# A change to a kernel

A Trainium2 kernel in Tile. Each change is traced through the code before it is run; then its result is given, and at the end why.

## The inputs

From the reference program:

~~~python
D_MODEL = 1024
BATCH = 1
SEQ = 2048
DEPTH = 1
CONV_WIDTH = D_MODEL
CONV_KERNEL = 31
HEAD_DIM = 64
N_Q_HEADS = 16
N_KV_HEADS = 4
GROUP = N_Q_HEADS // N_KV_HEADS
ATTN_WIDTH = N_Q_HEADS * HEAD_DIM
KV_WIDTH = N_KV_HEADS * HEAD_DIM
WINDOW = 128
BLOCK = 128
ROPE_THETA = 10000.0
RMS_EPS = 1e-5
LN_EPS = 1e-5
N_BRANCHES = 2
SECTION_WIDTHS = (
    2 * CONV_WIDTH,
    CONV_WIDTH,
    ATTN_WIDTH,
    KV_WIDTH,
    KV_WIDTH,
    ATTN_WIDTH,
    N_BRANCHES * D_MODEL,
)
SPLIT_POINTS = tuple(int(v) for v in np.cumsum(SECTION_WIDTHS)[:-1])
IN_WIDTH = sum(SECTION_WIDTHS)
kernel_name = "hybrid_conformer_conv_swa_sink_gated_block"
_drawn_inputs = setup_inputs
def setup_inputs(seed: int = 0) -> dict:
    key = jax.random.key(seed)
    ks = jax.random.split(key, 13)
    f32 = jnp.float32
    x = jax.random.normal(ks[0], (BATCH, SEQ, D_MODEL), f32)
    norm_g = 1.0 + 0.02 * jax.random.normal(ks[1], (DEPTH, D_MODEL), f32)
    w_in = jax.random.normal(ks[2], (DEPTH, D_MODEL, IN_WIDTH), f32) * D_MODEL ** -0.5
    conv_dw_w = jax.random.normal(ks[3], (DEPTH, CONV_KERNEL, CONV_WIDTH), f32) * CONV_KERNEL ** -0.5
    conv_dw_b = 0.02 * jax.random.normal(ks[4], (DEPTH, CONV_WIDTH), f32)
    conv_ln_g = 1.0 + 0.02 * jax.random.normal(ks[5], (DEPTH, CONV_WIDTH), f32)
    conv_ln_b = 0.02 * jax.random.normal(ks[6], (DEPTH, CONV_WIDTH), f32)
    w_conv_out = jax.random.normal(ks[7], (DEPTH, CONV_WIDTH, D_MODEL), f32) * CONV_WIDTH ** -0.5
    attn_sinks = 0.5 * jax.random.normal(ks[8], (DEPTH, N_Q_HEADS), f32)
    w_attn_out = jax.random.normal(ks[9], (DEPTH, ATTN_WIDTH, D_MODEL), f32) * ATTN_WIDTH ** -0.5
    w_out = jax.random.normal(ks[10], (DEPTH, D_MODEL, D_MODEL), f32) * D_MODEL ** -0.5
    final_norm_g = 1.0 + 0.02 * jax.random.normal(ks[11], (D_MODEL,), f32)
    return {"x": x, "norm_g": norm_g, "w_in": w_in, "conv_dw_w": conv_dw_w,
            "conv_dw_b": conv_dw_b, "conv_ln_g": conv_ln_g, "conv_ln_b": conv_ln_b,
            "w_conv_out": w_conv_out, "attn_sinks": attn_sinks, "w_attn_out": w_attn_out,
            "w_out": w_out, "final_norm_g": final_norm_g}
def setup_inputs(seed=0):
    import zlib
    import numpy as np
    out = dict(_drawn_inputs(seed))
    spreads = {}
    factors = {'norm_g': 8.0,
     'conv_dw_b': 25.215,
     'conv_ln_g': 108.55,
     'conv_ln_b': 106.38,
     'attn_sinks': 200.0,
     'final_norm_g': 22.616}
    for name, (base, spread) in spreads.items():
        noise = np.random.default_rng([zlib.crc32(name.encode()), seed]).standard_normal(out[name].shape)
        drawn = base * np.exp(spread * noise) if base else spread * noise
        out[name] = __import__('jax').numpy.asarray(drawn.astype(out[name].dtype))
    for name, factor in factors.items():
        out[name] = (out[name] * factor).astype(out[name].dtype)
    return out
~~~

## The kernel

This version passes the check below. Parts that the changes do not touch are left out, as marked.

~~~python
from collections import deque
from contextlib import ExitStack
from itertools import cycle
import numpy as np
import concourse.bass as bass
import concourse.tile as tile
from concourse import mybir
from concourse._compat import with_exitstack
from concourse.masks import make_identity
F32 = mybir.dt.float32
F32R = mybir.dt.float32r
I32 = mybir.dt.int32
AF = mybir.ActivationFunctionType
ALU = mybir.AluOpType
AX = mybir.AxisListType
P = 128
S = 2048
D = 1024
KC = D // P
T = 1024
NSWEEP = S // T
NB = T // P
TH = 512
TAPS = 31
HALO = TAPS - 1
HD = 64
NH = 16
NKV = 4
GQ = NH // NKV
C_GLU_A, C_GLU_B, C_CGATE, C_Q, C_K, C_V, C_AGATE, C_MC, C_MA = (
    0, 1024, 2048, 3072, 4096, 4352, 4608, 5632, 6656)
HH = HD // 2
E_Q, E_K = 3072 // P, 4096 // P
NR = TAPS + 3
EPS = 1e-5
NEG = -1e30
MM_US = 0.2275
LN_LAT = (14.0, 24.0)
LN_EVERY = 1.6
GLU_AFTER = (0, 6, 12, 16, 19, 22, 25, 28)
ROPE_EVERY = 3.2
CONV_EVERY = 2.4
ATT_EVERY = 13.8
LAT = (19.0, 16.0)
PRIO = 60
SCALE = HD ** -0.5
@with_exitstack
def hybrid_block(ctx: ExitStack, tc: tile.TileContext, x, xt, par_d, w_in, w_conv, sinks, w_attn, w_out,
# ... lines 49 to 51 left out
    const = ctx.enter_context(tc.tile_pool(name="const", bufs=1))
    slots = ctx.enter_context(tc.tile_pool(name="slots", bufs=1))
    stage = ctx.enter_context(tc.tile_pool(name="stage", bufs=4))
    work = ctx.enter_context(tc.tile_pool(name="work", bufs=2))
    mm_ps = ctx.enter_context(tc.tile_pool(name="mm_ps", bufs=3, space=bass.MemoryType.PSUM))
    tp_ps = ctx.enter_context(tc.tile_pool(name="tp_ps", bufs=3, space=bass.MemoryType.PSUM))
    cv_ps = ctx.enter_context(tc.tile_pool(name="cv_ps", bufs=1, space=bass.MemoryType.PSUM))
    dram = ctx.enter_context(tc.tile_pool(name="dram", bufs=1, space=bass.MemoryType.DRAM))
    x2, out2 = x[0], out[0]
    wout = w_out[0].rearrange("(k p) e -> p k e", p=P)
    def f(ap):
        return ap.bitcast(F32)
    H = [f"h{i}" for i in range(16)]
    A = [f"a{i}" for i in range(16)]
    C = [f"c{i}" for i in range(8)]
    X = [f"x{i}" for i in range(3)]
    WIDE = {"c6", "c7", "a14"}
    def slot(tag, shape, dt, name):
        n = int(np.prod(shape[1:]))
        full = 1024 + P if tag in WIDE else 1024
        t = slots.tile([P, full], dt, tag=tag, name=name)
        v = t[:, 0:n]
        if len(shape) == 3:
            v = v.rearrange("p (a b) -> p a b", b=shape[2])
        elif len(shape) == 4:
            v = v.rearrange("p (a b c) -> p a b c", b=shape[2], c=shape[3])
        return v
    def t2k(name, dt=F32):
        return work.tile([P, TH], dt, tag="t2k", name=name, bufs=5)
    rot = {}
    def next_of(key, tags):
        rot.setdefault(key, cycle(range(len(tags))))
        return tags[next(rot[key])]
    gn = const.tile([P, KC, 1], F32, name="gn")
    par = const.tile([P, KC, NR], F32, name="par")
    def load_gn():
        nc.sync.dma_start(out=gn, in_=par_d[:, 0:KC].unsqueeze(2))
    def load_par():
        nc.sync.dma_start(out=par, in_=par_d[:, KC:].rearrange("p (c j) -> p c j", j=NR))
    ident_r = const.tile([P, P], F32R, name="ident_r")
# ... lines 92 to 97 left out
    ones = const.tile([P, P], F32R, name="ones")
    dve.tensor_copy(out=ones, in_=ones_0)
    causal = const.tile([P, P], F32, name="causal")
# ... lines 101 to 103 left out
    tri = const.tile([P, HD], F32, name="tri")
# ... lines 105 to 107 left out
    tri_i = tri.bitcast(I32).unsqueeze(1).broadcast_to([P, 2, HD])
    eps = const.tile([P, 2], F32, name="eps_t")
# ... lines 110 to 112 left out
    sink_bc = const.tile([P, NH], F32, name="sink_bc")
    def load_sinks():
        for u in range(2):
            nc.sync.dma_start(out=sink_bc[u * HD:(u + 1) * HD], in_=sinks[u].partition_broadcast(HD))
    def tap(c, j):
        return par[:, c, j:j + 1]
    g_norm = gn
    def cbias(c):
        return par[:, c, TAPS:TAPS + 1]
    def lng(c):
        return par[:, c, TAPS + 1:TAPS + 2]
    def lnb(c):
        return par[:, c, TAPS + 2:TAPS + 3]
    glu_halo = const.tile([P, KC, HALO], F32, name="glu_halo")
    dve.memset(glu_halo, 0.0)
    spill = {n: dram.tile([NSWEEP * KC, P, T], F32, name=f"d_{n}")
             for n in ("ag", "cg", "ma", "mc")}
    d_q = dram.tile([P, 2, 2, S // HD, 2, P], F32, name="d_q")
    d_k = dram.tile([P, 2, 2, S // HD, 2, HD], F32, name="d_k")
    d_a = dram.tile([NSWEEP * NKV, P, 2, 2, T], F32, name="d_a")
    d_v = dram.tile([S // P, P, 2, NKV, P], F32, name="d_v")
    v_halo = const.tile([P, NKV, 2, HD], F32R, name="v_halo")
    v_last = const.tile([P, 2, P], F32, name="v_last")
    dve.memset(v_last, 0.0)
    class Line:
# ... lines 138 to 143 left out
        def spend(self, us):
            self.t += us
            if self.soon:
                self.soon.popleft()()
            while True:
                if self.bg and self.bg_t <= self.t:
                    self.bg.popleft()()
                    self.bg_t += self.every
                    continue
                if not self.bg:
                    self.bg_t = max(self.bg_t, self.t)
                due = sorted((c for c in self.late if c[0] <= self.t), key=lambda c: c[0])
                for c in due:
                    if c[2]():
                        self.late.remove(c)
                        self.step(c[1], c[2])
                        break
                else:
                    return
        def step(self, chain, ok):
            with tc.high_priority(offset=20 * PRIO):
                got = next(chain, None)
            if got is not None:
                self.t += got[0]
                self.late.append((self.t + got[1], chain, ok))
        def start(self, chain, ok=lambda: True):
            self.step(chain, ok)
        def after(self, us, chain, ok):
            self.late.append((self.t + us, chain, ok))
        def finish_bg(self):
            for ops in (self.soon, self.bg):
                while ops:
                    ops.popleft()()
        def finish(self):
            self.finish_bg()
            while self.late:
                self.t = max(self.t, min(c[0] for c in self.late))
                self.spend(0.1)
        def until(self, ok):
            while not ok():
                if self.bg:
                    self.bg.popleft()()
                else:
                    self.t = max(self.t, min(c[0] for c in self.late))
                    self.spend(0.1)
        def run(self, items):
            held = None
            for item in items:
                item[0]()
                if held is not None:
                    for us in held[1]():
                        self.spend(us)
                held = item
            for us in held[1]():
                self.spend(us)
            self.finish()
    line = Line()
    n_w = 84
    d_lo = dram.tile([n_w, 2, P, 4, P], F32, name="d_lo")
    lo_at, lo_stored = {}, set()
    def split_lo(out_, full, hi, eng):
        eng.tensor_tensor(out=out_, in0=full, in1=f(hi), op=ALU.subtract)
    def load_w(src, name, home=None, steps=None):
        parts = []
        at = lo_at.setdefault((src.tensor.name, src.offset), len(lo_at))
        def part(kh):
            if home is None:
                raw = stage.tile([P, 4, P], F32, tag="raw", name=f"raw_{name}{kh}")
                hi = stage.tile([P, 4, P], F32R, tag="whi", name=f"whi_{name}{kh}")
                lo = stage.tile([P, 4, P], F32R, tag="wlo", name=f"wlo_{name}{kh}")
            else:
                raw, hi, lo = (home[i][:, kh] for i in range(3))
            nc.sync.dma_start(out=raw, in_=src[:, 4 * kh:4 * kh + 4, :])
            act.copy(hi, raw)
            if (at, kh) in lo_stored:
                nc.sync.dma_start(out=f(lo), in_=d_lo[at, kh])
            else:
                split_lo(lo, raw, hi, dve if steps is not None else pool)
            parts.append((hi, lo))
        for kh in range(2):
            if steps is None:
                part(kh)
            else:
                steps.append(lambda kh=kh: part(kh))
        def keep(kh):
            if (at, kh) not in lo_stored:
                lo_stored.add((at, kh))
                nc.sync.dma_start(out=d_lo[at, kh], in_=f(parts[kh][1]))
        return lambda k: (parts[k // 4][0][:, k % 4, :], parts[k // 4][1][:, k % 4, :]), keep
    def product(ps, w, r, k, order=(0, 1, 2)):
        parts = ((w[0], r[:, 0, :]), (w[0], r[:, 1, :]), (w[1], r[:, 0, :]))
        for i, (a, b) in enumerate(parts[n] for n in order):
            pe.matmul(out=ps, lhsT=a, rhs=b, start=(k == 0 and i == 0), stop=(k == KC - 1 and i == 2))
    def small_bank(name):
        return tp_ps.tile([P, 4, P], F32, tag="tp", name=name).rearrange("p a b -> p (a b)")
    def project(src, rhs, name, evac, halves=(0, 1), small=False):
        got = {}
        def prefetch():
            got["w"] = load_w(src, name)
        def blocks():
            for half in halves:
                if small:
                    ps = small_bank(f"mm_{name}{half}")
                else:
                    ps = mm_ps.tile([P, TH], F32, tag="mm", name=f"mm_{name}{half}")
# ... lines 249 to 256 left out
        return prefetch, blocks, (src, name, evac)
    def front():
        return tc.high_priority(offset=20 * PRIO)
    def put_split(dst, src32, lo_eng):
        act.copy(dst[:, 0, :], src32)
        split_lo(dst[:, 1, :], src32, dst[:, 0, :], lo_eng)
    def make_tiles(tags, half, name):
        return [slot(tags[half * 8 + k], [P, 2, TH], F32R, f"{name}{half}_{k}") for k in range(KC)]
    raw_tags = cycle(("raw", "whi", "wlo"))
    def raw_tile(name):
        return stage.tile([P, TH], F32, tag=next(raw_tags), name=name)
    def load_x(s, half, k, to):
        nc.sync.dma_start(out=to, in_=xt[2 * s + half, k])
    def row_square(x, out_, ss):
        act.activation(out=out_, in_=x, func=AF.Square, accum_out=ss)
    def norm_chain(ss, bank, rs, wait, name):
        rt = work.tile([P, 2, 4], F32, tag="rt", name=f"{name}rt")
        act.activation(out=rt[:, 0], in_=ss, func=AF.Sqrt, bias=eps, scale=1.0 / D)
        dve.reciprocal(out=rt[:, 1], in_=rt[:, 0])
# ... lines 276 to 279 left out
        hi, lo = (t2k(f"{name}{p}", F32R) for p in "hl")
# ... lines 281 to 284 left out
        for i, part in enumerate((hi, lo)):
            pe.matmul(out=ms, lhsT=ones, rhs=part, start=(i == 0), stop=(i == 1))
        act.activation(out=rs, in_=ms, func=AF.Copy, scale=float(D))
        yield 2 * MM_US, 0.0
    def scaled_split(dst, src, k):
        act.activation(out=dst[:, 0, :], in_=src, func=AF.Copy, scale=g_norm[:, k, :])
        dve.scalar_tensor_tensor(out=dst[:, 1, :], in0=src, scalar=g_norm[:, k, :], in1=f(dst[:, 0, :]),
                                 op0=ALU.mult, op1=ALU.subtract)
    def put_h(dst, src, rs, k):
        dve.tensor_tensor(out=src, in0=src, in1=rs, op=ALU.mult)
        scaled_split(dst, src, k)
# ... lines 296 to 298 left out
    def opening(items):
        parts = [it[2] for it in items]
        names = [A[0:4], A[14:16] + X[1:3]]
        raw = []
# ... lines 303 to 307 left out
        rows = [[slot(t, [P, D], F32, f"row_{t}") for t in tags]
                for tags in (H[8:12], H[12:14] + H[6:8])]
        rs = slot(X[0], [P, 2, TH], F32, "rs0")
        ss = work.tile([P, 2, 4], F32, tag="ss0", name="ss0", bufs=1)
        acc = cv_ps.tile([P, T], F32, tag="acc", name="rs_bc")
        ws, steps = [], []
        for i, (src, name, _) in enumerate(parts[:4]):
# ... lines 315 to 319 left out
        def prefetch():
            steps[0][0]()
            load_gn()
            for k in range(KC):
                load_x(0, 0, k, raw[0][k])
                for at, i, kh in ((0, 1, 0), (3, 0, 1), (4, 1, 1)):
                    if k == at:
                        steps[i][kh]()
# ... lines 328 to 340 left out
        def leave(i, half, ps):
            with tc.high_priority(offset=PRIO):
                t = t2k(f"un{i}_{half}")
                dve.tensor_tensor(out=t, in0=ps, in1=rs[:, half], op=ALU.mult)
                parts[i][2](half, t)
        ps = {}
        def squares(half):
            for j in range(4):
                row_square(rows[half][j], rows[half][j], ss[:, half, j:j + 1])
        def first_blocks():
            for half in range(2):
                for i in range(2):
                    name = f"mm_{parts[i][1]}0{half}"
                    ps[i, half] = (small_bank(name) if half and i else
                                   mm_ps.tile([P, TH], F32, tag="mm", name=name))
                for k in range(KC):
                    scaled_split(u[half][k], raw[half][k], k)
                    for i in range(2):
                        product(ps[i, half], ws[i][0](k), u[half][k], k, (0, 2, 1))
                        yield 3 * MM_US
            squares(0)
        def spread(half):
            chain = norm_chain(ss[:, half], lambda: acc[:, half * TH:(half + 1) * TH], rs[:, half], 0.0, f"n{half}")
            with tc.high_priority(offset=2 * PRIO):
                us = sum(c[0] for c in chain)
            for i in range(2):
                leave(i, half, ps[i, half])
            return us
        def later(i, half):
            def blocks():
                name = f"mm_{parts[i][1]}0{half}"
                b = small_bank(name) if half == 0 else mm_ps.tile([P, TH], F32, tag="mm", name=name)
# ... lines 373 to 397 left out
        yield prefetch2, later(2, 0)
        yield (lambda: None), later(3, 0)
        yield (lambda: None), later(2, 1)
        yield (lambda: None), later(3, 1)
        yield (lambda: None), later(4, 0)
        yield (lambda: None), later(4, 1)
    def program():
        for s in range(NSWEEP):
            yield from sweep(s)
    def sweep(s):
        AT, HT = a_tags[s], h_tags[s]
        hT = ht if s == 0 else list(ht)
        def h_rhs(k, half):
            return hT[half][k]
        glu_slot = [C[7], C[6], AT[14], C[7], C[6], AT[14], C[7], AT[14]]
        glu, cv, acc, conv_done = {}, {}, {}, []
        conv_sum = []
        def conv_ops(c):
            ops = []
            def first():
                acc[c] = cv_ps.tile([P, T], F32, tag="acc", name=f"acc{s}_{c}")
                dve.tensor_scalar(out=acc[c], in0=glu[c][:, 0:T], scalar1=tap(c, 0), scalar2=cbias(c),
                                  op0=ALU.mult, op1=ALU.add)
            def nxt(j):
                to = acc[c]
                if j == TAPS - 1:
                    to = cv[c] = slot(C[c], [P, T], F32, f"cv{s}_{c}")
                dve.scalar_tensor_tensor(out=to, in0=glu[c][:, j:j + T], scalar=tap(c, j),
                                         in1=acc[c], op0=ALU.mult, op1=ALU.add)
                if j == TAPS - 1:
                    if not conv_done:
                        conv_sum.append(work.tile([P, T], F32, tag="ln0", name=f"csum{s}", bufs=1))
                        pool.tensor_copy(out=conv_sum[0], in_=cv[c])
                    else:
                        pool.tensor_tensor(out=conv_sum[0], in0=conv_sum[0], in1=cv[c], op=ALU.add)
                    conv_done.append(c)
                    if len(conv_done) == KC:
                        line.start(ln_chain())
            ops.append(first)
            for j in range(1, TAPS):
                ops.append(lambda j=j: nxt(j))
            return ops
        def glu_items(c):
            def ev_b(half, ps):
                if half == 0:
                    glu[c] = slot(glu_slot[c], [P, HALO + T], F32, f"glu{s}_{c}")
                    pool.tensor_copy(out=glu[c][:, 0:HALO], in_=glu_halo[:, c, :])
                o = HALO + half * TH
                act.activation(out=glu[c][:, o:o + TH], in_=ps, func=AF.Sigmoid)
            def ev_a(half, ps):
                g = glu[c][:, HALO + half * TH:HALO + (half + 1) * TH]
                dve.tensor_tensor(out=g, in0=ps, in1=g, op=ALU.mult)
                if half == 1:
                    if s + 1 < NSWEEP:
                        pool.tensor_copy(out=glu_halo[:, c, :], in_=glu[c][:, T:T + HALO])
                    line.bg.extend(conv_ops(c))
            return [project(w_in[C_GLU_B // P + c], h_rhs, f"gb{s}_{c}", ev_b),
                    project(w_in[C_GLU_A // P + c], h_rhs, f"ga{s}_{c}", ev_a)]
        stored = set()
        def gate_item(kind, col, func, e):
            def ev(half, ps):
                g = t2k(f"{kind}{s}_{e}_{half}")
                if func is None:
                    act.copy(g, ps)
                else:
                    act.activation(out=g, in_=ps, func=func)
                def store():
                    nc.sync.dma_start(out=spill[kind][s * KC + e, :, half * TH:(half + 1) * TH], in_=g)
                    if half == 1:
                        stored.add((kind, e))
                line.soon.append(store)
            return project(w_in[col // P + e], h_rhs, f"{kind}{s}_{e}", ev)
        def load_gate(kind, func, e, half):
            g = t2k(f"l{kind}{s}_{e}_{half}")
            nc.sync.dma_start(out=g, in_=spill[kind][s * KC + e, :, half * TH:(half + 1) * TH])
            act.activation(out=g, in_=g, func=func)
            return g
        cs = {}
        def load_rope(half):
            cs[half] = slot(AT[11 + half], [P, 2, TH], F32, f"cs{s}_{half}")
            t0 = s * T + half * TH
            nc.sync.dma_start(out=cs[half], in_=rope_t[:, :, t0:t0 + TH])
        def rope_items(name, e, store):
            first = {}
            def ev_a(half, ps):
                t = first[half] = slot(AT[4 + half], [P, 2, TH], F32, f"ra{s}_{name}_{half}")
                dve.tensor_tensor(out=t[:, 0, :], in0=ps, in1=cs[half][:, 0, :], op=ALU.mult)
                dve.tensor_tensor(out=t[:, 1, :], in0=ps, in1=cs[half][:, 1, :], op=ALU.mult)
            def ev_b(half, ps):
                a = first[half]
                b = slot(next_of("rb", [AT[6], AT[13]]), [P, 2, TH], F32, f"rb{s}_{name}_{half}")
                dve.tensor_tensor(out=b[:, 1, :], in0=ps, in1=cs[half][:, 1, :], op=ALU.mult)
                dve.tensor_tensor(out=b[:, 0, :], in0=ps, in1=cs[half][:, 0, :], op=ALU.mult)
                pool.tensor_tensor(out=a[:, 0, :], in0=a[:, 0, :], in1=b[:, 1, :], op=ALU.subtract)
                pool.tensor_tensor(out=a[:, 1, :], in0=a[:, 1, :], in1=b[:, 0, :], op=ALU.add)
                for i in range(2):
                    store(i, half, a[:, i, :])
            return [project(w_in[e], h_rhs, f"{name}a{s}", ev_a),
                    project(w_in[e + 1], h_rhs, f"{name}b{s}", ev_b)]
        def store_k(i, half, src):
            hl = slot(next_of("hl", AT[7:11]), [P, NB, 2, HD], F32R, f"hlk{s}_{half}_{i}")
            src = src.rearrange("p (b t) -> p b t", t=HD)
            act.copy(hl[:, :, 0], src)
            split_lo(hl[:, :, 1], src, hl[:, :, 0], dve)
            b0 = 2 * s * NB + half * NB
            for a in range(2):
                nc.sync.dma_start(out=d_k[:, a, i, b0:b0 + NB], in_=f(hl))
        pair, pend, draining = {}, deque(), [False]
        def drain():
            draining[0] = True
            yield 0.0, 4.0
            while pend:
                line.soon.append(pend.popleft())
                yield 0.0, 2.0
            draining[0] = False
        def flush():
            for ops in (line.soon, pend):
                while ops:
                    ops.popleft()()
        def store_q(r):
            def store(i, half, src):
                n = 2 * i + half
                if r % 2 == 0:
                    flush()
                    pair[n] = [slot(tags[n], [P, NB, 2, HD], F32R, f"hq{s}_{r}_{n}_{tags[n]}")
                               for tags in (AT[7:11], C[2:6])]
                hi, lo = (t[:, :, r % 2, :] for t in pair[n])
                src = src.rearrange("p (b t) -> p b t", t=HD)
                act.activation(out=hi, in_=src, func=AF.Copy, scale=SCALE)
                dve.scalar_tensor_tensor(out=lo, in0=src, scalar=SCALE, in1=f(hi), op0=ALU.mult,
                                         op1=ALU.subtract)
                if r % 2:
                    b0 = s * 2 * NB + NB * half
                    idle = not draining[0]
                    for a in range(2):
                        pend.append(lambda a=a: nc.sync.dma_start(
                            out=d_q[:, a, i, b0:b0 + NB, r // 2, :],
                            in_=f(pair[n][a]).rearrange("p b h t -> p b (h t)")))
                    if idle:
                        line.start(drain())
            return store
        vt, vg = {}, {}
        def v_item(i):
            def chain(half, vs):
                yield 0.0, 7.0
                tp = tp_ps.tile([P, 4, P], F32, tag="tp", name=f"tpv{s}_{i}_{half}")
# ... lines 544 to 557 left out
                for j in range(2):
# ... lines 559 to 564 left out
                    split_lo(lo, part, hi, dve)
                    nc.sync.dma_start(out=d_v[b0 + 2 * j:b0 + 2 * j + 2, :, 0, g2].rearrange("b p g d -> p b g d"),
                                      in_=f(vt[bp][:, :, g2]))
                nc.sync.dma_start(out=d_v[b0:b0 + 4, :, 1, g2].rearrange("b p g d -> p b g d"), in_=f(vd))
                yield 0.44, 0.0
            def ev(half, ps):
                vs = ps
                if not (s == 0 and i == 0):
                    vs = t2k(f"vs{s}_{i}_{half}")
                    act.copy(vs, ps)
                line.start(chain(half, vs))
            return project(w_in[C_V // P + i], h_rhs, f"v{i}{s}", ev)
        def v_of(g, b):
            if b < 0:
                return v_halo[:, g]
            return vt[b // 2][:, b % 2, g, :]
        def load_v(n):
            g, b0 = n // 2, s * NB + 4 * (n % 2)
            mix, da, db = (t[:, n % 2] for t in vg[0])
            low, high = slice(0, HD), slice(HD, P)
            n0 = 1 if b0 == 0 else 0
            if n0:
                dve.memset(f(mix[low, 0]), 0.0)
            def load(to, rows, kind, blk):
                nc.sync.dma_start(out=f(to), in_=d_v[blk, rows, kind, g].rearrange("b p d -> p b d"))
            load(mix[low, n0:], high, 0, slice(b0 + n0 - 1, b0 + 3))
            blk = slice(b0, b0 + 4)
            load(mix[high], low, 0, blk)
            for at in (low, high):
                load(da[at], low, 1, blk)
                load(db[at], high, 1, blk)
        done, qk = {}, {}
        def load_qk(n):
            if n >= NKV * NB:
                return
            g, b = divmod(n, NB)
            blk = s * NB + b
            t = slot(next_of("qk", AT[11:13]), [P, 2, 4 * P], F32R, f"qk{s}_{n}")
            q, k = t[:, 0, :].rearrange("p (b t) -> p b t", t=P), t[:, 1, :].rearrange("p (b a t) -> p b a t", a=2, t=HD)
            qk[n] = (q, k)
            fs = slice(g * HH, (g + 1) * HH)
            nc.sync.dma_start(out=f(q), in_=d_q[fs, :, :, 2 * blk:2 * blk + 2].rearrange("p a i b h t -> (p a i) (b h) t"))
            b0 = 2 * max(blk - 1, 0)
            nb = 2 * blk + 2 - b0
            nc.sync.dma_start(out=f(k[:, 4 - nb:]), in_=d_k[fs, :, :, b0:b0 + nb].rearrange("p a i b c t -> (p a i) b c t"))
        begun = set()
        def reload(n):
            load_v(n)
            return
            yield
        def prepare_attention():
            flush()
            load_qk(0)
            vg[0] = [slot(X[i], [P, 2, 4, P], F32R, f"v{'mab'[i]}{s}") for i in range(3)]
            for n in range(2):
                load_v(n)
            return
            yield
        def attention(n):
            g, b = divmod(n, NB)
            begun.add(n)
            u = f"{s}_{g}_{b}"
            blk = s * NB + b
            first = blk == 0
            q, k = qk.pop(n)
            load_qk(n + 1)
            scs = []
            for qh in range(2):
                scs.append(tp_ps.tile([P, 2, 2 * P], F32, tag="tp", name=f"sc{u}_{qh}"))
                c0 = (P - HD * qh) if first else 0
                for hp in range(2):
                    w = q[:, 2 * qh + hp, :]
                    for j in range(2):
                        pe.matmul(out=scs[qh][:, hp, c0:3 * HD], lhsT=w,
                                  rhs=k[:, qh + c0 // HD:qh + 3, j, :], start=(j == 0), stop=(j == 1))
            ss = slot(next_of("ss", AT[4:7] + AT[13:14]), [P, 1024], F32, f"ss{u}")
            sx = ss[:, 0:4 * (P + 4)].rearrange("p (h q) -> p h q", q=P + 4)
            sb, ext = sx[:, :, 0:P], sx[:, :, 0:P + 1]
            oT = ss[:, 768:1024].rearrange("p (a q) -> p a q", q=P)
            pool.tensor_copy(out=sx[:, :, P], in_=sink_bc[:, g * GQ:(g + 1) * GQ])
            if first:
                pool.memset(sb, NEG)
            with front():
                for qh, sc in enumerate(scs):
                    part = sb[:, 2 * qh:2 * qh + 2, :]
                    if not first:
                        act.copy(part, sc[:, :, 0:P])
                    elif qh:
                        act.copy(part[:, :, HD:], sc[:, :, HD:P])
                    dve.copy_predicated(out=part[:, :, 0:HD], mask=tri_i, data=sc[:, :, P:3 * HD])
            st = work.tile([P, 3, GQ], F32, tag="st", name=f"st{u}", bufs=4)
            ngm, den, rinv = (st[:, i, :] for i in range(3))
            dve.tensor_reduce(out=ngm, in_=ext, axis=AX.X, op=ALU.max, negate=True)
            for h in range(GQ):
                act.activation(out=ext[:, h, :], in_=ext[:, h, :], func=AF.Exp, bias=ngm[:, h:h + 1],
                               accum_out=den[:, h:h + 1])
            dve.reciprocal(out=rinv, in_=den)
            for h in range(GQ):
                act.activation(out=sb[:, h, :], in_=sb[:, h, :], func=AF.Copy, scale=rinv[:, h:h + 1])
            yield 0.90, LAT[0]
            tpp = tp_ps.tile([P, GQ, P], F32, tag="tp", name=f"tpp{u}")
            for h in range(GQ):
                pe.transpose(out=tpp[:, h, :], in_=sb[:, h, :], identity=ident)
            e2 = slice(s * KC + 2 * g, s * KC + 2 * g + 2)
            qs = slice(b * P, (b + 1) * P)
            pcg = slot(next_of("pc", AT[9:11]), [P, 1024], F32R, f"pc{u}")
            pc, ga = pcg[:, 0:TH], f(pcg[:, TH:TH + 2 * P]).rearrange("p (a q) -> p a q", q=P)
            nc.sync.dma_start(out=ga, in_=spill["ag"][e2, :, qs].rearrange("c p q -> p c q"))
            pt = slot(next_of("pt", AT[7:9]), [P, 2, TH], F32R, f"pt{u}")
            flat = tpp.rearrange("p h q -> p (h q)")
            with front():
                act.copy(pt[:, 0], flat)
                split_lo(pt[:, 1], flat, pt[:, 0], dve)
            for a in range(2):
                at = slice(a * HD, (a + 1) * HD)
                pool.affine_select(out=pc[at], in_=f(pt[0:HD, a]), pattern=[[0, 2 * GQ], [1, HD]],
                                   compare_op=ALU.is_ge, fill=0.0, base=0, channel_multiplier=-1)
            yield 0.44, LAT[1]
            ov = tp_ps.tile([P, TH], F32, tag="tp", name=f"ov{u}")
            mix, da, db = (t[:, n // 4 % 2, b % 4, :] for t in vg[0])
            for qh in range(2):
                cols = slice(qh * 2 * P, (qh + 1) * 2 * P)
                seq = [] if first and not qh else [((v_of(g, b - 1), mix)[qh], pt[:, a, cols]) for a in range(2)]
                seq.append(((da, db)[qh], pc[:, cols]))
                for i, (vv, pp) in enumerate(seq):
                    pe.matmul(out=ov[:, cols], lhsT=vv, rhs=pp, start=(i == 0), stop=(i == len(seq) - 1))
            if n % 4 == 3 and n // 4 + 2 < 2 * NKV:
                line.after(4.0, reload(n // 4 + 2), lambda: True)
            ovp = ov.rearrange("p (q i r t) -> p i r q t", q=2, i=2, r=2)
            rows = ((slice(0, HD), slice(HD, P)), (slice(HD, P), slice(0, HD)))
            to = [oT[own].rearrange("p i (q t) -> p i q t", t=HD) for own, _ in rows]
            with front():
                for r in range(2):
                    act.copy(to[r], ovp[rows[r][1], :, r])
                for r in range(2):
                    dve.tensor_tensor(out=to[r], in0=ovp[rows[r][0], :, r], in1=to[r], op=ALU.add)
            dve.tensor_tensor(out=oT, in0=oT, in1=ga, op=ALU.mult)
            hl = sb.rearrange("p (l c) q -> p l c q", c=2)
            act.copy(hl[:, 0].bitcast(F32R), oT)
            split_lo(hl[:, 1].bitcast(F32R), oT, hl[:, 0], dve)
            if n == NKV * NB - 1 and s + 1 < NSWEEP:
                pool.tensor_copy(out=v_halo, in_=f(vt[NB // 2 - 1][:, 1]).rearrange(
                    "p g (a d) -> p g a d", d=HD))
            yield 0.72, 4.0
            def store():
                nc.sync.dma_start(out=d_a[s * NKV + g, :, :, :, qs], in_=hl)
                done[n] = True
            line.soon.append(store)
        def start_attention():
            line.after(10.0, prepare_attention(), lambda: True)
            for n in range(NKV * NB):
                line.after(22.0 + n * ATT_EVERY, attention(n),
                           lambda n=n: (n > 0 or 0 in qk or 0 in begun) and (n not in begun or ("ag", 2 * (n // NB) + 1) in stored))
            line.every = CONV_EVERY
            start_tail()
        ln = {}
        def ln_parts(src, name):
            parts = []
            for half in range(2):
                full = src[:, half * TH:(half + 1) * TH]
                hi, lo = (t2k(f"{name}{p}{s}_{half}", F32R) for p in "hl")
                act.copy(hi, full)
                split_lo(lo, full, hi, dve)
                parts.append((hi, lo))
            return parts
        def ln_stats(parts, name):
            st = []
            for half in range(2):
                st.append(mm_ps.tile([P, TH], F32, tag="mm", name=f"{name}{s}_{half}"))
                for i in range(2):
                    pe.matmul(out=st[half], lhsT=ones, rhs=parts[half][i], start=(i == 0), stop=(i == 1))
            return st
        def ln_center(c):
            dve.tensor_tensor(out=cv[c], in0=cv[c], in1=ln["mu"], op=ALU.subtract)
            if c == 0:
                ln["v"] = work.tile([P, T], F32, tag="ln0", name=f"vsum{s}", bufs=1)
            for half in range(2):
                hs = slice(half * TH, (half + 1) * TH)
                if c == 0:
                    act.activation(out=ln["v"][:, hs], in_=cv[c][:, hs], func=AF.Square)
                else:
                    q = t2k(f"sq{s}_{c}_{half}")
                    act.activation(out=q, in_=cv[c][:, hs], func=AF.Square)
                    dve.tensor_tensor(out=ln["v"][:, hs], in0=ln["v"][:, hs], in1=q, op=ALU.add)
        def ln_recip(i):
            r = ln["r"][:, i * (T // 4):(i + 1) * (T // 4)]
            dve.reciprocal(out=r, in_=r)
        def ln_apply(c):
            dve.tensor_tensor(out=cv[c], in0=cv[c], in1=ln["r"], op=ALU.mult)
            act.activation(out=cv[c], in_=cv[c], func=AF.Silu, scale=lng(c), bias=lnb(c))
        def ln_chain():
            parts = ln_parts(conv_sum[0], "csum")
            yield 0.0, LN_LAT[0]
            st = ln_stats(parts, "lnmu")
            ln["mu"] = slot(X[0], [P, T], F32, f"mu{s}")
            for half in range(2):
                act.copy(ln["mu"][:, half * TH:(half + 1) * TH], st[half])
            line.every = LN_EVERY
            line.bg.extend([lambda c=c: ln_center(c) for c in range(KC)])
            line.bg.append(lambda: line.start(ln_chain2()))
            yield 4 * MM_US, 0.0
        def ln_chain2():
            parts = ln_parts(ln["v"], "vsum")
            yield 0.0, LN_LAT[1]
            st = ln_stats(parts, "lnvar")
            ln["r"] = slot(X[1], [P, T], F32, f"rstd{s}")
            for half in range(2):
                act.activation(out=ln["r"][:, half * TH:(half + 1) * TH], in_=st[half], func=AF.Sqrt, bias=eps)
            work_ops = [lambda i=i: ln_recip(i) for i in range(4)]
            line.bg.extend(work_ops + [lambda c=c: ln_apply(c) for c in range(KC)])
            line.late.append((line.t, u_chain(), lambda: len(uT) > 0))
            yield 4 * MM_US, 0.0
        aT, uT = [[None] * KC, [None] * KC], []
        def gated(dst, kind, e, half, other):
            g = load_gate(kind, AF.Silu, e, half)
            dve.tensor_tensor(out=g, in0=g, in1=other(), op=ALU.mult)
            put_split(dst, g, dve)
        def a_op(e, h):
            aT[h][e] = slot(AT[8 * h + e], [P, 2, TH], F32R, f"aT{s}_{h}_{e}")
            nc.sync.dma_start(out=f(aT[h][e]), in_=d_a[s * NKV + e // 2, :, :, e % 2, h * TH:(h + 1) * TH])
        a_ops = [lambda e=e, h=h: a_op(e, h) for h in range(2) for e in range(KC)]
        def u_op(e, h):
            gated(uT[h][e], "cg", e, h, lambda: cv[e][:, h * TH:(h + 1) * TH])
            stored.add(("u", e, h))
        def u_chain():
            for e in range(KC):
                line.bg.extend([lambda e=e, h=h: u_op(e, h) for h in range(2)])
            return
            yield
        def a_chain():
            for op in a_ops:
                op()
                yield 0.0, 1.5
        def start_tail():
            line.late.append((line.t, a_chain(), lambda: NKV * NB - 1 in done))
        def start_u():
            uT.extend(make_tiles(HT, h, f"uT{s}_") for h in range(2))
# ... lines 802 to 806 left out
        def ahead(item, work):
            def blocks():
                work()
                yield from item[1]()
            return item[0], blocks
# ... lines 812 to 830 left out
        mp = {}
        def ya_item(e, first):
            def ev(half, ps):
                if half == 0:
                    line.until(lambda: ("u", e, 1) in stored)
                    mp[e] = slot(C[e], [P, T], F32, f"mp{s}_{e}")
                act.copy(mp[e][:, half * TH:(half + 1) * TH], ps)
# ... lines 838 to 841 left out
            def first_blocks():
                start_u()
                if None in aT[0] + aT[1]:
                    line.finish()
                yield from blocks()
            return prefetch, first_blocks
        mT = []
        def yc_item(e):
            def ev(half, ps):
                if not mT:
                    mT.extend(make_tiles(AT, h, f"mT{s}_") for h in range(2))
                ga, g = (load_gate(kind, AF.Sigmoid, e, half) for kind in ("ma", "mc"))
                dve.tensor_tensor(out=ga, in0=mp[e][:, half * TH:(half + 1) * TH], in1=ga, op=ALU.mult)
                dve.tensor_tensor(out=g, in0=ps, in1=g, op=ALU.mult)
                pool.tensor_tensor(out=g, in0=g, in1=ga, op=ALU.add)
                put_split(mT[half][e], g, dve)
            return project(w_conv[e], lambda k, half: uT[half][k], f"yc{s}_{e}", ev)
# ... lines 859 to 863 left out
        gb = work.tile([P, D], F32, tag="ln0", name=f"gb{s}", bufs=1)
# ... lines 865 to 871 left out
        def next_square(b):
            if b % 4 == 0:
                nx["ss"] = work.tile([P, 3, 4], F32, tag="ss", name=f"ss{s + 1}_{b}")
            r0 = (s + 1) * T + b * P
            for i in range(2):
                raw = raw_tile(f"xs{s + 1}_{b}_{i}")
                nc.sync.dma_start(out=raw, in_=x2[r0:r0 + P, i * TH:(i + 1) * TH])
                row_square(raw, t2k(f"sq{s + 1}_{b}_{i}"), nx["ss"][:, i, b % 4:b % 4 + 1])
        def next_norm(half):
            ss = nx["ss"]
            dve.tensor_tensor(out=ss[:, 2], in0=ss[:, 0], in1=ss[:, 1], op=ALU.add)
            return norm_chain(ss[:, 2], lambda: small_bank(f"n{s + 1}{half}ms"), nx["rs"][:, half], 12.0,
                              f"n{s + 1}{half}")
        def next_h(half, k):
            raw = raw_tile(f"xh{s + 1}_{half}_{k}")
            load_x(s + 1, half, k, raw)
            put_h(ht[half][k], raw, nx["rs"][:, half], k)
# ... lines 889 to 903 left out
        def load_wo(n, k):
            raw = raw_tile(f"rawo{s}_{n}_{k}")
            nc.sync.dma_start(out=raw, in_=wout[:, k, n * TH:(n + 1) * TH])
            w = slot(C[k], [P, 2, TH], F32R, f"wo{s}_{n}_{k}")
            act.copy(w[:, 0, :], raw)
            split_lo(w[:, 1, :], raw, w[:, 0, :], dve)
            wo[(n, k)] = w
        last = {}
        def part_scaled(n, b):
            ns = slice(n * TH, (n + 1) * TH)
            last[n] = t2k(f"ylast{n}")
            dve.tensor_tensor(out=last[n], in0=y[b][:, ns], in1=gb[:, ns], op=ALU.mult)
        def finish_block(n, b, ps):
# ... lines 917 to 927 left out
            rs = work.tile([P, 2], F32, tag="rs", name=f"yrs{s}_{b}")
# ... lines 929 to 943 left out
        def out_item(n, b):
            r0 = s * T + b * P
            def prefetch():
                if n == 0:
                    y[b] = slot(HT[b], [P, T], F32, f"y{s}_{b}")
                    nc.sync.dma_start(out=y[b], in_=x2[r0:r0 + P, :])
                    yss[b] = work.tile([P, 2], F32, tag="yss", name=f"yss{s}_{b}", bufs=NB)
            def blocks():
                ps = mm_ps.tile([P, TH], F32, tag="mm", name=f"o{s}_{n}_{b}")
# ... lines 953 to 971 left out
def tiles_of(w, cols):
    return np.ascontiguousarray(w[:, cols].reshape(KC, P, -1, P).transpose(2, 1, 0, 3))
def columns():
    cols = np.arange(7680)
    half = np.arange(HH)
    q = [C_Q + (g * GQ + r) * HD + i * HH + half for r in range(GQ) for i in range(2) for g in range(NKV)]
    k = [C_K + g * HD + i * HH + half for i in range(2) for g in range(NKV)]
    cols[C_Q:C_K], cols[C_K:C_V] = np.concatenate(q), np.concatenate(k)
    return cols
def rope_tables():
    inv = (10000.0 ** (-np.arange(0, HD, 2, dtype=np.float32) / np.float32(HD)).astype(np.float64))
    inv = inv.astype(np.float32)
    ang = (np.arange(S, dtype=np.float32)[:, None] * inv[None, :]).astype(np.float32)
    c = np.cos(ang.astype(np.float64)).astype(np.float32)
    n = np.sin(ang.astype(np.float64)).astype(np.float32)
    return np.ascontiguousarray(np.tile(np.stack([c.T, n.T], 1), (NKV, 1, 1)))
def kernel(**inputs):
# ... lines 989 to 993 left out
    rows = np.concatenate([a["conv_dw_w"][0], a["conv_dw_b"], a["conv_ln_g"], a["conv_ln_b"]])
# ... lines 995 to 1010 left out
    for name, a in given:
        a = np.ascontiguousarray(a)
        arrays[f"in_{name}_dram"] = a
        args.append(nc.dram_tensor(f"in_{name}_dram", a.shape, F32, kind="ExternalInput").ap())
    args.append(nc.dram_tensor("out_0_dram", (1, S, D), F32, kind="ExternalOutput").ap())
# ... lines 1016 to 1021 left out
~~~

## The check

Each version is built for the chip and then run in the instruction-level simulator with its race detector on. The run must end, and the outputs must be finite and agree with the reference within bounds. A version can fail by a data race, a semaphore race, a deadlock, NaN or inf, wrong values, a read of memory that it has not written, or a refusal by the build. The simulator fills memory that was never written with NaN and refuses most reads of bytes that still belong to an earlier tile. Tile gives a tile its slot at its first write; tiles of one tag take their slots in the order in which the code first writes them, while other ready work may be reordered; a deadlock over slots is found when the kernel is built.

## Change 1, to the kernel above

~~~diff
--- before.py
+++ after.py
@@ -198,11 +198,14 @@
                 self.spend(us)
             self.finish()
     line = Line()
+    def od(op):
+        tc.stamp_issue_order_token(op.ins, "chain")
+        return op
     n_w = 84
     d_lo = dram.tile([n_w, 2, P, 4, P], F32, name="d_lo")
     lo_at, lo_stored = {}, set()
     def split_lo(out_, full, hi, eng):
-        eng.tensor_tensor(out=out_, in0=full, in1=f(hi), op=ALU.subtract)
+        return eng.tensor_tensor(out=out_, in0=full, in1=f(hi), op=ALU.subtract)
     def load_w(src, name, home=None, steps=None):
         parts = []
         at = lo_at.setdefault((src.tensor.name, src.offset), len(lo_at))
@@ -416,14 +419,14 @@
             ops = []
             def first():
                 acc[c] = cv_ps.tile([P, T], F32, tag="acc", name=f"acc{s}_{c}")
-                dve.tensor_scalar(out=acc[c], in0=glu[c][:, 0:T], scalar1=tap(c, 0), scalar2=cbias(c),
-                                  op0=ALU.mult, op1=ALU.add)
+                od(dve.tensor_scalar(out=acc[c], in0=glu[c][:, 0:T], scalar1=tap(c, 0), scalar2=cbias(c),
+                                     op0=ALU.mult, op1=ALU.add))
             def nxt(j):
                 to = acc[c]
                 if j == TAPS - 1:
                     to = cv[c] = slot(C[c], [P, T], F32, f"cv{s}_{c}")
-                dve.scalar_tensor_tensor(out=to, in0=glu[c][:, j:j + T], scalar=tap(c, j),
-                                         in1=acc[c], op0=ALU.mult, op1=ALU.add)
+                od(dve.scalar_tensor_tensor(out=to, in0=glu[c][:, j:j + T], scalar=tap(c, j),
+                                            in1=acc[c], op0=ALU.mult, op1=ALU.add))
                 if j == TAPS - 1:
                     if not conv_done:
                         conv_sum.append(work.tile([P, T], F32, tag="ln0", name=f"csum{s}", bufs=1))
@@ -644,24 +647,28 @@
             pool.tensor_copy(out=sx[:, :, P], in_=sink_bc[:, g * GQ:(g + 1) * GQ])
             if first:
                 pool.memset(sb, NEG)
-            with front():
-                for qh, sc in enumerate(scs):
-                    part = sb[:, 2 * qh:2 * qh + 2, :]
-                    if not first:
-                        act.copy(part, sc[:, :, 0:P])
-                    elif qh:
-                        act.copy(part[:, :, HD:], sc[:, :, HD:P])
-                    dve.copy_predicated(out=part[:, :, 0:HD], mask=tri_i, data=sc[:, :, P:3 * HD])
+            parts = [sb[:, 2 * qh:2 * qh + 2, :] for qh in range(2)]
+            for qh, part in enumerate(parts):
+                if not first:
+                    od(act.copy(part, scs[qh][:, :, 0:P]))
+                elif qh:
+                    od(act.copy(part[:, :, HD:], scs[qh][:, :, HD:P]))
+            yield 0.90, 0.8
+            for part, sc in zip(parts, scs):
+                od(dve.copy_predicated(out=part[:, :, 0:HD], mask=tri_i, data=sc[:, :, P:3 * HD]))
             st = work.tile([P, 3, GQ], F32, tag="st", name=f"st{u}", bufs=4)
             ngm, den, rinv = (st[:, i, :] for i in range(3))
-            dve.tensor_reduce(out=ngm, in_=ext, axis=AX.X, op=ALU.max, negate=True)
+            od(dve.tensor_reduce(out=ngm, in_=ext, axis=AX.X, op=ALU.max, negate=True))
+            yield 0.0, 1.2
             for h in range(GQ):
-                act.activation(out=ext[:, h, :], in_=ext[:, h, :], func=AF.Exp, bias=ngm[:, h:h + 1],
-                               accum_out=den[:, h:h + 1])
-            dve.reciprocal(out=rinv, in_=den)
+                od(act.activation(out=ext[:, h, :], in_=ext[:, h, :], func=AF.Exp, bias=ngm[:, h:h + 1],
+                                  accum_out=den[:, h:h + 1]))
+            yield 0.0, 3.3
+            od(dve.reciprocal(out=rinv, in_=den))
+            yield 0.0, 0.6
             for h in range(GQ):
-                act.activation(out=sb[:, h, :], in_=sb[:, h, :], func=AF.Copy, scale=rinv[:, h:h + 1])
-            yield 0.90, LAT[0]
+                od(act.activation(out=sb[:, h, :], in_=sb[:, h, :], func=AF.Copy, scale=rinv[:, h:h + 1]))
+            yield 0.0, LAT[0] - 5.9
             tpp = tp_ps.tile([P, GQ, P], F32, tag="tp", name=f"tpp{u}")
             for h in range(GQ):
                 pe.transpose(out=tpp[:, h, :], in_=sb[:, h, :], identity=ident)
@@ -672,14 +679,14 @@
             nc.sync.dma_start(out=ga, in_=spill["ag"][e2, :, qs].rearrange("c p q -> p c q"))
             pt = slot(next_of("pt", AT[7:9]), [P, 2, TH], F32R, f"pt{u}")
             flat = tpp.rearrange("p h q -> p (h q)")
-            with front():
-                act.copy(pt[:, 0], flat)
-                split_lo(pt[:, 1], flat, pt[:, 0], dve)
+            od(act.copy(pt[:, 0], flat))
+            yield 0.44, 0.5
+            od(split_lo(pt[:, 1], flat, pt[:, 0], dve))
             for a in range(2):
                 at = slice(a * HD, (a + 1) * HD)
                 pool.affine_select(out=pc[at], in_=f(pt[0:HD, a]), pattern=[[0, 2 * GQ], [1, HD]],
                                    compare_op=ALU.is_ge, fill=0.0, base=0, channel_multiplier=-1)
-            yield 0.44, LAT[1]
+            yield 0.0, LAT[1] - 0.5
             ov = tp_ps.tile([P, TH], F32, tag="tp", name=f"ov{u}")
             mix, da, db = (t[:, n // 4 % 2, b % 4, :] for t in vg[0])
             for qh in range(2):
@@ -693,19 +700,21 @@
             ovp = ov.rearrange("p (q i r t) -> p i r q t", q=2, i=2, r=2)
             rows = ((slice(0, HD), slice(HD, P)), (slice(HD, P), slice(0, HD)))
             to = [oT[own].rearrange("p i (q t) -> p i q t", t=HD) for own, _ in rows]
-            with front():
-                for r in range(2):
-                    act.copy(to[r], ovp[rows[r][1], :, r])
-                for r in range(2):
-                    dve.tensor_tensor(out=to[r], in0=ovp[rows[r][0], :, r], in1=to[r], op=ALU.add)
-            dve.tensor_tensor(out=oT, in0=oT, in1=ga, op=ALU.mult)
+            for r in range(2):
+                od(act.copy(to[r], ovp[rows[r][1], :, r]))
+            yield 0.72, 0.6
+            for r in range(2):
+                od(dve.tensor_tensor(out=to[r], in0=ovp[rows[r][0], :, r], in1=to[r], op=ALU.add))
+            od(dve.tensor_tensor(out=oT, in0=oT, in1=ga, op=ALU.mult))
+            yield 0.0, 1.6
             hl = sb.rearrange("p (l c) q -> p l c q", c=2)
-            act.copy(hl[:, 0].bitcast(F32R), oT)
-            split_lo(hl[:, 1].bitcast(F32R), oT, hl[:, 0], dve)
+            od(act.copy(hl[:, 0].bitcast(F32R), oT))
+            yield 0.0, 0.5
+            od(split_lo(hl[:, 1].bitcast(F32R), oT, hl[:, 0], dve))
             if n == NKV * NB - 1 and s + 1 < NSWEEP:
                 pool.tensor_copy(out=v_halo, in_=f(vt[NB // 2 - 1][:, 1]).rearrange(
                     "p g (a d) -> p g a d", d=HD))
-            yield 0.72, 4.0
+            yield 0.0, 1.0
             def store():
                 nc.sync.dma_start(out=d_a[s * NKV + g, :, :, :, qs], in_=hl)
                 done[n] = True
~~~

### Trace

1. The diff, hunk by hunk.
 - `od(op)` calls `tc.stamp_issue_order_token(op.ins, "chain")` and returns the op. `split_lo` now returns its instruction.
 - Conv taps: both DVE instructions pass through `od`. Operands (`acc[c]`, `glu[c]`, `cv[c]`) are unchanged.
 - Scores and softmax: `front()` goes, and one stretch becomes five stretches with yields. Tiles: `scs` (tag `tp`, 3 banks), `ss` (4 tags), `st` (bufs 4).
 - Probabilities: a yield falls between `act.copy(pt[:, 0], flat)` and the split. Tiles: `tpp`, `pt` (2 tags), `pc` (2 tags).
 - Output: yields fall between the copies from `ov`, the adds and gate, the `hl` copy and the `hl` split. Tiles: `ov`, `oT`, `hl`.

2. Are the operands still the same? `parts[0]` is `sb[:, 0:2, :]` and `parts[1]` is `sb[:, 2:4, :]`, equal to the old `part` for `qh` 0 and 1. For a first block, `qh` 0 gets no copy and stays at `NEG` beyond column HD; `qh` 1 gets columns HD to P. The `zip(parts, scs)` loop then writes columns 0 to HD of both from `sc[:, :, P:3 * HD]`, after the copies as before. All copies now precede both predicated copies, but each half touches only its own two heads. The values are the same.

3. Do the yields break a local? `attention(n)` is a generator, so each chain keeps its own `sb`, `ext`, `st`, `pt`, `oT` and `hl`. The name `parts` is local to it; the `parts` in `ln_parts` belongs to another function. `store` closes over this chain's `hl`. `hl[:, 0]` overlays heads 0 and 1 of `sb`, whose last reads, the transposes, are traced several yields earlier, and Tile tracks that order. Nothing is read before it is written.

4. Does the longer span of `scs` exhaust the `tp` banks? Chain n writes two tiles, then waits 0.8 after a 0.90 cost before the predicated copies read them. Chain n+1 starts 13.8 later, so on schedule the two banks are freed well before it. If chain n is held there by its ok test, chain n+1 can take the third bank, and its second score tile waits for `copy_predicated` of chain n. By its operands, that instruction needs its own score matmuls, its own ACT copy where there is one, tri and, in a first block, the `NEG` memset. None of these needs the waiting tile, so, the order token aside, the wait resolves even when traced late.

5. Can the order token close a cycle? Taken as an order among stamped instructions of one engine, it adds edges from earlier traced to later traced ones. A cycle needs a stamped instruction that waits for something only a later stamped one allows. First candidates are the conv taps. `first()` waits on the single `acc` buffer, released by the last tap of c-1, which is traced earlier on DVE. `cv[6]` takes `C[6]`, used by `glu` 1 and 4; `cv[7]` takes `C[7]`, used by `glu` 0, 3 and 6. Their stamped readers are earlier taps. `C[2:6]` also serves the `hq` tiles, whose releases are DMAs from `pend`, and `prepare_attention` calls `flush()`. Those DMAs carry no token. No cycle starts here.

6. Second candidate: `ss`. `next_of("ss", AT[4:7] + AT[13:14])` gives chain n+4 the slot of chain n. `act.copy(part, ...)` of chain n+4 is stamped and must wait for chain n's `d_a` store. If any stamped ACT step of chain n were traced after it, there would be a cycle. The distance is 4 * 13.8 = 55.2. The new chain sums as 0.90+0.8, then 1.2, 3.3, 0.6, 13.1, then 0.44+0.5, 15.5, then 0.72+0.6, 1.6, 0.5, 1.0, which is 40.76. The old one was 0.90+19+0.44+16+0.72+4 = 41.06. Late pickup adds up to about one product (3 * 0.2275 = 0.68) per yield, some 8 over a dozen yields, giving about 49. That is still below 55.2, with roughly 6 to spare.

7. Does the gate test lengthen it? The ok test asks for `("ag", 2 * (n // NB) + 1) in stored` once n is in `begun`. It used to bite 19 after the first stretch and now bites 0.8 after. For n = 0 the start is 22.0 after `start_attention`. One projection is 2 * 8 * 0.6825 = 10.92, so two take 21.84. If `start_attention` runs at the beginning of the first two ag items, gate 1 is stored near then. Their placement is in lines left out. For g = 1 the first chain starts at 22 + 8 * 13.8 = 132.4, which leaves a long time for gate 3. A hold of more than about 6 at n = 0 would threaten the `ss` order; the printed lines do not show one.

8. Middle and last chains. `pt` is held from its copy to the PV matmuls, about 16.5, against reuse after 27.6. `pc` with `ga` is held to the gate multiply, about 18, also under 27.6. `st` with four buffers is held about 6, against 55.2. `reload` is queued 4.0 after the PV of n % 4 == 3. Chains 13.8 apart keep their PV order, so chain n-1 has its PV matmuls traced before that reload. After n = 31, `done[31]` is set inside `store`, which the last step appends, so `a_chain` still starts after every `d_a` store has been traced.

9. Same-engine neighbours and dropped guards. `front()` only raised priority and carried no wait, so removing it drops no dependency. Tile derives the ACT to DVE waits on `part`, `pt`, `to[r]` and `hl` from accesses. On PSUM, the ACT copy and DVE add of `ov` touch one bank. The add reads `to[r]`, which the copy writes, so they are ordered; Tile also serializes same-bank pairs of two engines within one tile. Outside a first block, the predicated copy writes the same `sx` tile as the ACT copy, in columns that overlap (0 to HD against 0 to P), so it waits.

10. Operand rules: `act.copy`, `copy_predicated`, `tensor_reduce` and `activation` keep their operands, dtypes and memories. No pool instruction gains a PSUM operand. The Trainium skill does not say how the token call behaves; whether every builder returns an object with `.ins` is not settled here.

11. Weighing. Values and slot contents are unchanged, and dependencies remain derived from accesses. The riskiest new access is the stamped `act.copy` of chain n+4 into the `ss` slot of chain n. It is kept safe by `22.0 + n * ATT_EVERY` against a chain of about 41 to 49. The remaining danger is a deadlock if gate 1 is stored late. The forecast is that the version passes.

Verdict before the run: it passes the check (chance of passing: 72 in 100).

### Result

The version deadlocked.

~~~text
DeadlockException: Deadlock detected!
Tile glu0_5_3804 (needed by I-3805, InstTensorCopy from kernel.py::447) is waiting for a slot of tag 'a14' of pool 'slots' (bufs=1); all of that tag's slots are held by glu0_2_1814.
Tile glu0_6_4442 (needed by I-4443, InstTensorCopy from kernel.py::447) is waiting for a slot of tag 'c7' of pool 'slots' (bufs=1); all of that tag's slots are held by glu0_3_2501.
Tile ss0_0_6_2656 (needed by I-2657, InstTensorCopy from kernel.py::647) is waiting for a slot of tag 'a6' of pool 'slots' (bufs=1); all of that tag's slots are held by ss0_0_2_2096.
Tile ss0_0_4_2367 (needed by I-2368, InstTensorCopy from kernel.py::647) is waiting for a slot of tag 'a4' of pool 'slots' (bufs=1); all of that tag's slots are held by ss0_0_0_1877.
Tile ss0_0_7_2803 (needed by I-2804, InstTensorCopy from kernel.py::647) is waiting for a slot of tag 'a13' of pool 'slots' (bufs=1); all of that tag's slots are held by ss0_0_3_2222.
Tile ss0_0_5_2521 (needed by I-2522, InstTensorCopy from kernel.py::647) is waiting for a slot of tag 'a5' of pool 'slots' (bufs=1); all of that tag's slots are held by ss0_0_1_1976.
Tile pc0_0_2_2312 (needed by I-2313, InstDMACopy from kernel.py::679) is waiting for a slot of tag 'a9' of pool 'slots' (bufs=1); all of that tag's slots are held by pc0_0_0_2235.
Tile pc0_0_3_2452 (needed by I-2453, InstDMACopy from kernel.py::679) is waiting for a slot of tag 'a10' of pool 'slots' (bufs=1); all of that tag's slots are held by pc0_0_1_2244.
Tile qk0_7_2643 (needed by I-2644, InstDMACopy from kernel.py::609) is waiting for a slot of tag 'a12' of pool 'slots' (bufs=1); all of that tag's slots are held by qk0_5_2354.
Tile pt0_0_2_2314 (needed by I-2315, InstTensorCopy from kernel.py::682) is waiting for a slot of tag 'a7' of pool 'slots' (bufs=1); all of that tag's slots are held by pt0_0_0_2237.
[cut]
~~~

## Trying a fix

Step 7 names the hold; step 6 its consequence. `ss0_0_3_2222` precedes `pc0_0_0_2235` and `pc0_0_1_2244`, so chains 0 and 1 waited; `ss0_0_4_2367` then waits for `ss0_0_0_1877`. The list is cut. The gate must again hold only the stretch that loads `ga`.

~~~diff
--- before.py
+++ after.py
@@ -611,5 +611,5 @@
             nb = 2 * blk + 2 - b0
             nc.sync.dma_start(out=f(k[:, 4 - nb:]), in_=d_k[fs, :, :, b0:b0 + nb].rearrange("p a i b c t -> (p a i) b c t"))
-        begun = set()
+        begun, softmaxed = set(), set()
         def reload(n):
             load_v(n)
@@ -669,4 +669,5 @@
             for h in range(GQ):
                 od(act.activation(out=sb[:, h, :], in_=sb[:, h, :], func=AF.Copy, scale=rinv[:, h:h + 1]))
+            softmaxed.add(n)
             yield 0.0, LAT[0] - 5.9
             tpp = tp_ps.tile([P, GQ, P], F32, tag="tp", name=f"tpp{u}")
@@ -724,5 +725,5 @@
             for n in range(NKV * NB):
                 line.after(22.0 + n * ATT_EVERY, attention(n),
-                           lambda n=n: (n > 0 or 0 in qk or 0 in begun) and (n not in begun or ("ag", 2 * (n // NB) + 1) in stored))
+                           lambda n=n: (n > 0 or 0 in qk or 0 in begun) and (n not in softmaxed or ("ag", 2 * (n // NB) + 1) in stored))
             line.every = CONV_EVERY
             start_tail()
~~~

Chain 0 now runs its softmax before the gate can hold it, nominally until 41.9. The message suggests the gate opened near 44, so the last stamped step should fall near 67, before chain 4 at 77.2. Every `ga` load still follows its store. No tile is added. The remaining risk is a late pickup that inverts stamped steps around a `tp` bank, which the first deadlock may have hidden; passing remains more likely. Chance of passing: 80 in 100.

The patched version passed the check.

The pass shows that moving the hold behind the softmax is enough; the three edits passed together, and the patched version was not run on a chip. It does not tell which wait closed the ring, since the stamps and the `tp` banks were not tested apart. The patch cures the fault and keeps all the stamps and yields of the change. When the test opens was not printed: the 44 and 67 remain estimates, and the run shows neither.

## Why change 1 failed

The rule, from the code, with the blocked slots taken from the message: stamped instructions of one engine keep their traced order, so a slot must not be wanted by a stamped instruction traced before a stamped one that its release needs. Before the change the gate test bit only after the softmax had been traced, 18.2 later in the chain's schedule, and the ACT work carried no stamp that fixed its order. The slots alone may also close the ring. If `ov` of chain 0 is traced after the score tiles of chain 4, `tpp` of chain 2, waiting for `pt0_0_0_2237`, and the two score tiles of chain 4, waiting for `ss0_0_0_1877`, can hold all three `tp` banks that `ov` needs one of.

On a chip. The build stops while the instructions are being ordered, so no program exists and nothing reaches a chip.

The trace in hindsight. Step 7 went wrong. It saw that the test "now bites 0.8 after" and that "A hold of more than about 6 at n = 0 would threaten the `ss` order", then set both aside because the storing time of gate 1 was not printed. Step 6's sum of 40.76 is right, but its 49 contains no hold, and step 11 called the `ss` slot safe on that same figure.

The printed code was enough for strong suspicion. The old version needed the gate only at 22 + 0.90 + 19 = 41.9, so nothing showed it stored by 23.7. A gate arriving at 41.9 leaves chain 0 about 18 later than before, against a margin of 6.

Step 8 left the hold out too: its 27.6 for `pt` and `pc` assumes chains 13.8 apart, while chains held together leave together. Step 4 considered the hold, but only for the score tiles of neighbouring chains, and not for an `ov` tile that comes behind the scores of chain n+4. The patched version keeps the `ss` rotation, with the hold moved behind the softmax.

To carry over. When a chain is cut by new yields or its instructions get a fixed issue order, find where each hold test now bites, add the hold to the chain's length, and compare it with the reuse distance of every rotating tag. A hold that bites earlier than before may close a cycle, through a fixed issue order or through the order in which tiles of one tag are first written.
